# A change to a kernel

A Trainium2 kernel in Tile. Each change is traced through the code before it is run; then its result is given, and at the end why.

## The inputs

From the reference program:

~~~python
D_MODEL = 1024
BATCH = 1
SEQ = 256
DEPTH = 2
N_META = 16
N_A_LAYERS = DEPTH // 2
N_B_LAYERS = DEPTH - N_A_LAYERS
CONV_W = 3
N_HEADS = 8
QK_NOPE_DIM = 128
QK_ROPE_DIM = 64
V_DIM = 128
Q_RANK = 384
KV_RANK = 256
ROPE_THETA = 10000.0
Q_BLOCK = 128
N_GROUPS = 8
EXPERTS_PER_GROUP = 8
N_EXPERTS = N_GROUPS * EXPERTS_PER_GROUP
TOP_K_IN_GROUP = 2
D_EXPERT = 256
EXPERT_BLOCK = 128
NORM_EPS = 1e-6
MIX_WIDTH = 2 * D_MODEL
HEAD_DIM = 128
HGRN_WIDTH = MIX_WIDTH // 2
NSA_WIDTH = MIX_WIDTH - HGRN_WIDTH
HGRN_HEADS = HGRN_WIDTH // HEAD_DIM
NSA_HEADS = NSA_WIDTH // HEAD_DIM
NSA_KV_GROUPS = 2
NSA_HEADS_PER_GROUP = NSA_HEADS // NSA_KV_GROUPS
KV_WIDTH = NSA_KV_GROUPS * HEAD_DIM
N_BRANCHES = 3
HGRN_CHUNK = 64
CMP_BLOCK = 32
CMP_STRIDE = 16
SEL_BLOCK = 64
N_SELECT = 16
WINDOW = 512
ROPE_THETA_2 = 500000.0
ROT_DIM = HEAD_DIM // 4
FORCE_SCORE = 1e4
IN_COLS = sum(IN_SPLITS)
_drawn_inputs = setup_inputs
def setup_inputs(seed=0):
    out = dict(first_inputs(seed))
    for name, value in second_inputs(seed + 1).items():
        if name != "x":
            out[name + "_2"] = value
    return out
def setup_inputs(seed=0):
    import zlib
    import numpy as np
    out = dict(_drawn_inputs(seed))
    spreads = {}
    factors = {'kv_norm_g': 6.676,
     'ckv_norm_g': 6.503,
     'cq_norm_g': 8.0,
     'cmp_pos_k_2': 8.0,
     'cmp_b1_k_2': 64.0,
     'cmp_b1_v_2': 8.0}
    for name, (base, spread) in spreads.items():
        noise = np.random.default_rng([zlib.crc32(name.encode()), seed]).standard_normal(out[name].shape)
        drawn = base * np.exp(spread * noise) if base else spread * noise
        out[name] = __import__('jax').numpy.asarray(drawn.astype(out[name].dtype))
    for name, factor in factors.items():
        out[name] = (out[name] * factor).astype(out[name].dtype)
    return out
~~~

## The kernel

This version passes the check below. Parts that the changes do not touch are left out, as marked.

~~~python
from contextlib import ExitStack, contextmanager
from itertools import chain
import numpy as np
import concourse.bass as bass
import concourse.tile as tile
from concourse import mybir
from concourse.bass import ds
F32 = mybir.dt.float32
BF16 = mybir.dt.bfloat16
F32R = mybir.dt.float32r
I32 = mybir.dt.int32
U32 = mybir.dt.uint32
AF = mybir.ActivationFunctionType
ALU = mybir.AluOpType
AX = mybir.AxisListType
PSUM = bass.MemoryType.PSUM
D = 1024
KT = 8
S = 256
META = 16
T = META + S
TILES = ((0, 16), (16, 128), (144, 128))
NE = 64
FE = 256
CAP = 32
BIG = 512
MAXOV = 16
EPS = 1e-6
NEG = -1e30
WSLOT = KT * T
WBUFS = 20
LEVELS = (64, 32, 16, 8, 4, 2)
SPLITS = (("hq", 1024), ("hf", 1024), ("hi", 1024), ("hz", 1024), ("nq", 1024), ("kc", 256), ("vc", 256),
          ("ks", 256), ("vs", 256), ("kw", 256), ("vw", 256), ("ng", 24), ("nz", 1024))
OFF = {}
# ... lines 36 to 39 left out
def const_arrays():
# ... lines 41 to 48 left out
    c1["iota1"] = np.tile(np.arange(1, CAP + 1)[None], (128, 1))
    c1["emask"] = (p[:, None] // CAP == np.arange(4)[None])
    c1["pcol1"] = p[:, None] + np.ones((1, 1))
    c1["iota64"] = np.tile(np.arange(64)[None], (128, 1))
    c1["thr"] = np.tile(CAP * np.arange(1, 9)[None], (128, 1))
    ev, cv = np.meshgrid(np.arange(64), np.arange(1, 9), indexing="ij")
    c1["ovbase"] = np.tile((ev * BIG + cv * CAP).reshape(1, -1), (128, 1))
# ... lines 56 to 74 left out
    c2["cval"] = np.stack([(p >= 31), np.ones(128)], 1)
    half = 16
    inv = f(500000.0) ** (f(-2.0) * np.arange(half, dtype=f) / f(32))
    for nm, pos in (("b", np.arange(S)), ("c", np.minimum(16 * n + 31, S - 1))):
        ang = (pos.astype(f)[:, None] * inv[None, :]).astype(f)
# ... lines 80 to 100 left out
class Builder:
    def __init__(self, tc, a, out, lays, stop=None, dbg=None):
        self.tc, self.nc, self.a, self.out = tc, tc.nc, a, out
        self.lays = lays
        self.stop, self.dbg = stop, dbg
        self.ev = 0
    def wload(self, src, kt, cols):
        w = self.wp.tile([128, WSLOT], F32, name="w", tag="w")
        v = w[:, :kt * cols].rearrange("p (k c) -> p k c", k=kt)
        self.nc.sync.dma_start(out=v, in_=src.rearrange("(k p) c -> p k c", p=128))
        return v
    def wload_flat(self, src):
        w = self.wp.tile([128, WSLOT], F32, name="w", tag="w")[:, :KT * 256]
        self.nc.sync.dma_start(out=w, in_=src)
        return w
    def wload_four(self, src):
        w = self.wp.tile([128, WSLOT], F32, name="w", tag="w")[:, :KT * 256]
        self.nc.sync.dma_start(out=w.rearrange("p (e k m) -> p e k m", e=4, k=2), in_=src)
        return w
    def half(self, name, dt=F32):
        if name in self.halves:
            return self.halves.pop(name)
        w = self.wp.tile([128, WSLOT], dt, name=name, tag="w")
        self.halves[name] = w[:, 1024:2048]
        return w[:, :1024]
    def slot(self, name, n=T, dt=F32):
        w = self.wp.tile([128, WSLOT], dt, name=name, tag="w")
        return w[:, :KT * n].rearrange("p (k t) -> p k t", k=KT)
    def ahead(self, n):
        while self.plan_i < len(self.plan) and len(self.ready) < n:
            self.ready.append(self.plan[self.plan_i]())
            self.plan_i += 1
    def take(self):
        self.ahead(1)
        w = self.ready.pop(0)
        self.taken += 1
        self.ahead(self.depth)
        return w
    def make_plan(self):
        a, P = self.a, []
        kinds = self.kinds = {}
        def dense(src, c0, n, kind=self.split_w, g=None):
            k = src.shape[0] // 128
            P.append(lambda: self.wload(src[:, c0:c0 + n], k, n))
            kinds[len(P) - 1] = lambda w: kind(w, self.vec[g] if g else None)
        def moe(layer, following):
            for q in range(NE // 4):
                if q == NE // 4 - EARLY:
# ... lines 149 to 166 left out
        def first_mla():
            dense(a["w_dkv"], 0, 256, g="kv")
            dense(a["w_dq"][0], 0, 256, g="mix1")
        moe(0, first_mla)
        dense(a["w_dq"][0], 256, 128, g="mix1")
        dense(a["w_dkv"], 256, 64, self.split_rope, "kv")
        for src, i, n in (("ukv", 0, 1024), ("uq", 0, 384), ("uq", 1, 384), ("uq", 2, 384), ("ukv", 1, 1024), ("uq", 3, 384)):
            if src == "ukv":
                dense(a["w_ukv"], n * i, n, g="ckv")
            else:
                dense(a["w_uq"][0], n * i, n, self.split_heads, "cq0")
        for half in range(2):
            for g in range(2):
                dense(a["w_o"][0, 512 * half:512 * half + 512], 512 * g, 512)
        moe(1, lambda: [dense(a["w_in_2"][0], OFF["hq"] + c, 256) for c in (0, 256)])
        for l in range(2):
            for nm, c0, n in ORDER2[l == 0:]:
# ... lines 184 to 187 left out
                else:
                    for c in range(c0, c0 + n, 256):
                        dense(a["w_in_2"][l], OFF[nm] + c, 256)
            for half in range(2):
                for g in range(4):
                    s = a["w_out_2"][l, 1024 * half:1024 * half + 1024]
                    dense(s, 256 * g, 256)
        self.plan, self.plan_i, self.ready, self.halves = P, 0, [], {}
        self.taken, self.parts = 0, []
        self.depth = DEPTH['conv']
        self.nscr = (1, 6)
    def copy(self, out, in_, eng=None, scale=1.0):
        if eng is None:
            self.ev += 1
            eng = "av"[self.ev % 2]
        if eng == "a":
            f = AF.Copy if isinstance(scale, float) else AF.Identity
            self.nc.scalar.activation(out=out, in_=in_, func=f, scale=scale)
        elif isinstance(scale, float):
            self.nc.vector.tensor_copy(out, in_)
        else:
            self.nc.vector.tensor_scalar(out, in_, scale, None, op0=ALU.mult)
    def mm(self, out, lhsT, rhs, start, stop):
        self.nc.tensor.matmul(out, lhsT, rhs, start=start, stop=stop)
    def bank(self, tag="mm"):
        return self.pp.tile([128, 512], F32, name=tag, tag=tag, bufs=self.banks.get(tag))
    def banked(self, name, **tags):
        self.banks = tags
        return self.tc.tile_pool(name=name, bufs=1, space=PSUM)
    def split(self, x, hi, lo, g=None):
        nc = self.nc
        if g is None:
            nc.scalar.activation(out=hi, in_=x, func=AF.Copy)
            self.sub(lo, x, hi)
            return hi, lo
        for k in range(x.shape[1]):
            col, h = g[:, k:k + 1], hi[:, k].bitcast(F32)
            nc.scalar.activation(out=hi[:, k], in_=x[:, k], func=AF.Identity, scale=col)
            nc.vector.scalar_tensor_tensor(lo[:, k], x[:, k], col, h, op0=ALU.mult, op1=ALU.subtract)
        return hi, lo
    def sub(self, lo, x, hi):
        V, h = self.nc.vector, hi.bitcast(F32)
        if len(x.shape) == 3 and x.shape[1] * x.shape[2] >= 1024:
            m = (x.shape[1] + 1) // 2
            for k in (slice(0, m), slice(m, x.shape[1])):
                V.tensor_tensor(out=lo[:, k], in0=x[:, k], in1=h[:, k], op=ALU.subtract)
        else:
            V.tensor_tensor(out=lo, in0=x, in1=h, op=ALU.subtract)
    def presplit(self, n):
        while len(self.parts) < n and self.taken in self.kinds:
            f = self.kinds[self.taken]
            self.parts.append(f(self.take()))
    def take_split(self):
        self.presplit(2)
        return self.parts.pop(0)
    def split_w(self, w, g):
        K, n = w.shape[1], w.shape[2]
        return self.split(w, *[t[:, :K * n].rearrange("p (k c) -> p k c", k=K) for t in self.pair()], g)
    def pair(self):
        return [self.wp.tile([128, WSLOT], F32R, name="w" + x, tag="w") for x in "hl"]
    def split_heads(self, w, g):
        pair = [t[:, :3 * 384].rearrange("p (k c) -> p k c", k=3) for t in self.pair()]
        src = w.rearrange("p k (h c) -> p k h c", c=192)
        for lo, hi, o in ((0, 128, slice(0, 256)), (128, 192, slice(256, 384))):
            self.split(src[:, :, :, lo:hi], *[t[:, :, o].rearrange("p k (h c) -> p k h c", h=2) for t in pair], g)
        return pair
    def split_rope(self, w, g):
        pair = [self.half("wk", F32R).rearrange("p (k j c) -> p k j c", k=KT, j=2) for _ in range(2)]
        for k in range(KT):
            self.copy(w[:, k], w[:, k], "a", g[:, k:k + 1])
        for j in range(2):
            self.split(w, *[t[:, :, j] for t in pair])
        return [t.rearrange("p k j c -> p k (j c)") for t in pair]
    def dense(self, out, w, x, ws, xs=slice(None), start=True, stop=True):
        K = w[0].shape[1]
        for k in range(K):
            for a, (l, r) in enumerate(((w[0], x[0]), (w[0], x[1]), (w[1], x[0]))):
                self.mm(out, l[:, k, ws], r[:, k, xs], start and k == a == 0, stop and k == K - 1 and a == 2)
    def split_x(self, name, src, n, g=None, new=None):
        l, h = self.slot(name, n, F32R), self.slot(name + "h", n, F32R)
        for k in range(KT):
            x = src[:, k]
            if g is not None:
                x = new("nx", [128, n])
                self.nc.vector.tensor_scalar(x, src[:, k], g[:, k:k + 1], None, op0=ALU.mult)
            self.split(x, h[:, k], l[:, k])
        return h, l
    def sumsq(self, new, src, n, g=None):
        nc = self.nc
        acc, last = new("acc", [128, n]), []
        for k in range(KT):
            sq = acc if k == 0 else new("sq", [128, n])
            nc.scalar.activation(out=sq, in_=src[:, k], func=AF.Square, scale=1.0 if g is None else g[:, k:k + 1])
            if k >= KT - 2:
                last.append(sq)
            elif k:
                nc.vector.tensor_add(acc, acc, sq)
        return [acc] + last
    def total(self, terms, n, tag="mm"):
        ps = self.bank(tag)
        for i, t in enumerate(terms):
            self.mm(ps[:, :n], self.ones, t, i == 0, i == len(terms) - 1)
        return ps[:, :n]
    def column(self, row, tiles, pool, name):
        c = pool.tile([128, len(tiles)], F32, name=name, tag=name)
        p = self.bank()
        for i, (t0, n) in enumerate(tiles):
            self.mm(p[:n, i:i + 1], row[:, t0:t0 + n], self.ident[:, 0:1], True, True)
        for i, (t0, n) in enumerate(tiles):
            self.nc.vector.tensor_copy(c[:n, i:i + 1], p[:n, i:i + 1])
        return c
    def scratch(self, pool):
        def maker(tag, bufs):
            return lambda name, shape: pool.tile(shape, F32, name=name, tag=tag, bufs=bufs)
        return maker("big", self.nscr[0]), maker("small", self.nscr[1])
    def rsqrt(self, new, ss, dim, r=None):
        nc, V = self.nc, self.nc.vector
        sh = list(ss.shape)
        ms = new("ms", sh)
        V.tensor_scalar(ms, ss, 1.0 / dim, EPS, op0=ALU.mult, op1=ALU.add)
        r = new("rstd", sh) if r is None else r
        nc.scalar.activation(out=r, in_=ss, func=AF.Ln, scale=1.0 / dim, bias=self.eps[:sh[0]])
        nc.scalar.activation(out=r, in_=r, func=AF.Exp, scale=-0.5)
        V.tensor_mul(ms, ms, r)
        V.scalar_tensor_tensor(ms, ms, -0.5, r, op0=ALU.mult, op1=ALU.mult)
        V.scalar_tensor_tensor(r, ms, 1.5, r, op0=ALU.add, op1=ALU.mult)
        return r
    @contextmanager
    def in_order(self, *engines, after=False):
        traced = self.nc.cur_bb.bb.instructions
        n = len(traced)
        yield
        for e in engines:
            last = [i for i in traced[:n] if i.engine == e.engine][-1:] if after else []
            mine = last + [i for i in traced[n:] if i.engine == e.engine]
            for a, b in zip(mine, mine[1:]):
                self.tc.add_manual_dep(b, a.name, mybir.DependencyInfo(
                    mybir.DependencyClass.NoSync, mybir.DependencyReason.DATA), reason="in_order")
    def exp_ln(self):
        self.tc.keep_in_program_order(self.nc.scalar.preload_act_table_set("natural_log_exp_and_others"))
    def mark(self, label):
        if MARKS is not None:
            MARKS.append((int(self.nc.get_next_instruction_name().split("-")[1]), label))
    def dump(self, name, ap):
        if self.dbg and name in self.dbg:
            self.nc.sync.dma_start(out=self.dbg[name], in_=ap)
    def build(self):
        nc, tc, a = self.nc, self.tc, self.a
        with ExitStack() as st:
# ... lines 337 to 339 left out
            self.wp = st.enter_context(tc.tile_pool(name="wp", bufs=WBUFS))
            with ExitStack() as s1:
                self.start(st, s1)
                self.conv()
                self.dump("h1", self.hT)
                if self.stop == "conv":
                    return
                self.moe(0)
                self.dump("h2", self.hT)
                if self.stop == "moe0":
                    return
                self.mla()
                self.dump("h3", self.hT)
                if self.stop == "mla":
                    return
                self.moe(1)
                self.dump("h4", self.hT)
                if self.stop == "moe1":
                    return
            self.block2()
    def load_consts(self, pool, i):
        c = pool.tile([128, self.a[f"const{i}"].shape[1]], F32, name=f"const{i}")
        self.nc.sync.dma_start(out=c, in_=self.a[f"const{i}"])
        self.c.update({k: c[:, o:o + n] for k, (o, n) in self.lays[i].items()})
    def start(self, st, s1):
        nc, tc, a = self.nc, self.tc, self.a
        self.kp = kp = st.enter_context(tc.tile_pool(name="kp", bufs=1))
        self.cp = cp = s1.enter_context(tc.tile_pool(name="c1", bufs=1))
        self.c, self.vec = {}, {}
        self.mark("load")
        self.exp_ln()
        self.hT = self.slot("hT")
        with self.banked("ldp", mm=4) as self.pp:
            xs = []
            for i, (t0, n) in enumerate(TILES):
                x = self.half("x")
                nc.sync.dma_start(out=x[:n], in_=a["meta_tokens"] if i == 0 else a["x"][0, t0 - META:t0 - META + n])
                xs.append(x[:n])
# ... lines 378 to 380 left out
            self.eps = kp.tile([128, 1], F32, name="eps")
            nc.vector.memset(self.eps, EPS)
            self.three = kp.tile([128, 1], F32, name="three")
            nc.vector.memset(self.three, 1.5)
            self.load_vectors(0, (
                ("mix", a["norm_mix_g"]), ("ffn", a["norm_ffn_g"]), ("conv", a["conv_w"][0, :, 0, :]),
                ("kv", a["kv_norm_g"]), ("fin", a["final_norm_g"]), ("ckv", a["ckv_norm_g"]), ("cq", a["cq_norm_g"])))
            self.ahead(self.depth)
# ... lines 389 to 393 left out
    def load_vectors(self, i, table):
        nc = self.nc
        raw = self.cp.tile([128, 128], F32, name="raw", tag="raw")
        cols = self.kp.tile([128, 128], F32, name=f"vec{i}")
        o = 0
        for name, v in table:
            L = v.shape[0] if len(v.shape) == 2 else 1
# ... lines 401 to 409 left out
    def start_more(self):
# ... lines 411 to 415 left out
        for l in range(2):
            self.gpk.append(cp.tile([128, KT], F32, name=f"gpk{l}"))
            nc.sync.dma_start(out=self.gpk[l], in_=a["norm_ffn_g"][l].rearrange("(p k) -> p k", k=KT))
        self.gg = self.kp.tile([128, KT], F32, name="gg")
# ... lines 420 to 422 left out
        self.ones16 = cp.tile([128, 128], BF16, name="ones16")
        nc.gpsimd.tensor_copy(self.ones16, self.ones)
        self.before16 = cp.tile([128, 128], BF16, name="before16")
        nc.gpsimd.tensor_copy(self.before16, self.c["before"])
    def only2(self, hT):
        nc, tc = self.nc, self.tc
        with ExitStack() as st:
            self.make_plan()
            self.wp = st.enter_context(tc.tile_pool(name="wp", bufs=WBUFS))
# ... lines 432 to 440 left out
    def add_h(self, k, ps, t0=0):
        self.nc.vector.tensor_add(self.hT[:, k, t0:], self.hT[:, k, t0:], ps)
    def conv(self):
        nc, tc, a = self.nc, self.tc, self.a
        V = nc.vector
        self.mark("conv")
        with tc.tile_pool(name="cv", bufs=1) as cp, self.banked("cvp", mm=5, lg=1, tp=2) as self.pp:
            new = self.scratch(cp)[1]
            hn = self.split_x("hn", self.hT, T, self.vec["mix0"], new)
            self.presplit(2)
            cw = [self.vec[f"conv{s}"] for s in range(3)]
            r, r2 = [cp.tile([128, T], F32, name=nm) for nm in ("r", "r2")]
            yh, yl = self.slot("yh", T, F32R), self.slot("yl", T, F32R)
            for g in range(4):
                if g == 1:
                    self.start_more()
                cs = cp.tile([128, 2, T], F32, name="cs", bufs=2)
                z = cp.tile([128, 2, T + 2], F32, name="z", bufs=2)
# ... lines 459 to 490 left out
    def router(self, layer, new, lgt, tpt):
        nc, V, a = self.nc, self.nc.vector, self.a
        self.layer = layer
        self.tiles = TILES[layer:]
# ... lines 495 to 497 left out
        rt = self.cp.tile([128, KT, 72], F32, name="rt", tag="rt")
        nc.scalar.dma_start(out=rt[:, :, 0:8], in_=a["w_grp"][layer].rearrange("(k p) e -> p k e", p=128))
        nc.scalar.dma_start(out=rt[:, :, 8:72], in_=a["w_exp"][layer].rearrange("(k p) e -> p k e", p=128))
        with self.in_order(V, after=True):
            V.tensor_tensor(out=rt, in0=rt, in1=g[:, :, None].to_broadcast([128, KT, 72]), op=ALU.mult)
        self.hp = [[self.half("hp0" if n < 128 else "hp", F32R).rearrange("t (k p) -> t k p", k=KT) for _ in "hl"]
                   for _, n in self.tiles]
        if b0 == 0:
# ... lines 506 to 525 left out
        lgs = self.cp.tile([72, T], F32, name="lgs", tag="lgs")[:, :nT]
        self.copy(lgs, lg[:72, :nT], "a")
        pl = self.bank(tpt)
        self.L = self.cp.tile([128, 3, 72], F32, name="L", tag="L")
# ... lines 530 to 534 left out
        self.ssum = self.cp.tile([128, 3], F32, name="ssum", tag="ssum")
# ... lines 536 to 544 left out
    def by_tile(self, out, p, n):
        nt, first = len(self.tiles), int(self.b0 == 0)
        if first:
            self.nc.vector.tensor_copy(out[:META, 0], p[:META, 0:n])
        self.nc.vector.tensor_copy(out[:, first:nt], p[:, n * first:n * nt].rearrange("p (i c) -> p i c", c=n))
    def token_major(self, quarter, tag="mm"):
        nc, rest = self.nc, []
        for i, (t0, n) in enumerate(self.tiles):
            p = self.bank(tag)
            for q in range(2):
                nc.tensor.transpose(p[:n, 128 * q:128 * q + 128], self.hT[:, 2 * quarter + q, t0:t0 + n], self.ident)
            hi, lo = [t[:n, :, 32 * quarter:32 * quarter + 32].rearrange("t k p -> t p k") for t in self.hp[i]]
            x = p[:n, :256].rearrange("t (p k) -> t p k", k=8)
            nc.scalar.activation(out=hi, in_=x, func=AF.Copy)
            rest.append(lambda lo=lo, x=x, hi=hi: nc.vector.tensor_tensor(out=lo, in0=x, in1=hi.bitcast(F32), op=ALU.subtract))
        return rest
    def route(self, mp, rp):
        nc, c = self.nc, self.c
        V = nc.vector
        def tl(name, shape, dt=F32):
            p = mp if name in ("cm", "code", "counts", "wt", "g5") else rp
            return p.tile(shape, dt, name=name, tag=name)
        with self.in_order(nc.tensor):
            with self.in_order(V):
                chosen = self.choose(mp, tl)
        return chosen[-1], lambda: self.weigh(tl, *chosen[:-1])
    def keep_busy(self, n):
        p = self.bank("idle")
        for i in range(n):
            self.nc.tensor.transpose(p[:, 128 * (i % 4):128 * (i % 4) + 128], self.ident, self.ident)
    def choose(self, mp, tl):
        nc, c = self.nc, self.c
        V = nc.vector
        tiles, b0, nt, nT = self.tiles, self.b0, len(self.tiles), self.nT
        first = int(tiles[0][1] < 128)
        L = self.L[:, :nt]
# ... lines 581 to 589 left out
        V.tensor_copy(gf, gi[:, :, 0:1])
        oh = tl("oh", [128, nt, 8])
        i64 = c["iota64"]
        V.tensor_tensor(out=oh, in0=i64[:, None, 0:8].to_broadcast([128, nt, 8]),
                        in1=gf.to_broadcast([128, nt, 8]), op=ALU.is_equal)
        tmp = tl("tmp8", [128, nt, 8, 8])
        V.tensor_tensor(out=tmp, in0=L[:, :, 8:72].rearrange("p i (g e) -> p i e g", g=8),
                        in1=oh[:, :, None, :].to_broadcast([128, nt, 8, 8]), op=ALU.mult)
        ein = tl("ein", [128, nt, 8])
        V.tensor_reduce(out=ein, in_=tmp, axis=AX.X, op=ALU.add)
# ... lines 600 to 627 left out
    def weigh(self, tl, oh2, asg, cm, L, gm, em):
        nc, c = self.nc, self.c
        V = nc.vector
        tiles, nt, i64 = self.tiles, len(self.tiles), c["iota64"]
# ... lines 632 to 670 left out
    def select(self, mp, j):
        nt = len(self.tiles)
        sel = mp.tile([128, nt, 8 * CAP], F32R, name="sel", bufs=2)
        sh = [128, nt, 8, CAP]
        self.nc.vector.tensor_tensor(out=sel.rearrange("p i (e c) -> p i e c", e=8),
                                     in0=self.cm[:, :, 8 * j:8 * j + 8, None].to_broadcast(sh),
                                     in1=self.c["iota1"][:, None, None, :].to_broadcast(sh), op=ALU.is_equal)
        return sel
    def overflow(self, mp, counts):
        nc, c = self.nc, self.c
        V = nc.vector
        big = self.slot("ovl", 256).rearrange("p k t -> p (k t)")
        fl, rk, scr = [big[:, 512 * i:512 * i + 512] for i in range(3)]
        fl = fl.rearrange("p (e c) -> p e c", e=NE)
# ... lines 685 to 689 left out
        cnt = mp.tile([1, 1], I32, name="cnt")
        V.tensor_copy(cnt, rk[0:1, NE * 8 - 1:NE * 8])
        V.scalar_tensor_tensor(fl2, rk, c["pcol1"], fl2, op0=ALU.is_equal, op1=ALU.mult)
        ov = mp.tile([128, 2], F32, name="ov")
# ... lines 694 to 702 left out
        ovb = mp.tile([128, MAXOV], F32, name="ovb")
        V.tensor_copy(ovb, p[:, :MAXOV])
        ove = mp.tile([1, MAXOV], I32, name="ove")
        V.tensor_copy(ove, p[0:1, MAXOV:2 * MAXOV])
        return cnt, ovb, ove
    def gather(self, sel, nE, tag="pa", eng=None):
        M = CAP * nE
        xg = self.slot("xg", M)
        kb = 2 if nE > 1 else KT
        for k0 in range(0, KT, kb):
            self.gather2(xg, k0, kb, sel, M, tag, eng)
        return xg
    def gather2(self, xg, k0, kb, sel, M, tag, eng):
        p = self.bank(tag)
        for k in range(k0, k0 + kb):
            pairs = [(i, a) for i in range(len(self.tiles)) for a in range(2)]
            for i, a in pairs:
                self.mm(p[:, M * (k - k0):M * (k - k0) + M], self.hp[i][a][:, k], sel[:, i],
                        (i, a) == pairs[0], (i, a) == pairs[-1])
        for k in range(k0, k0 + kb):
            self.copy(xg[:, k], p[:, M * (k - k0):M * (k - k0) + M], eng, self.gpk[self.layer][:, k:k + 1])
    def enter(self, sel, take):
        xg, ws, pg = self.slot("xg", 8 * CAP), take(), self.bank("pg")
        for i in range(KT // 2 + 1):
            if i < KT // 2:
                self.gather2(xg, 2 * i, 2, sel, 8 * CAP, "pa", "a")
            for k in range(2):
                for e in range(4 if i else 0):
                    r = CAP * e
                    self.mm(pg[r:r + CAP, :256], xg[:, 2 * i - 2 + k, r:r + CAP], ws[i - 1][:, 512 * e + 256 * k:512 * e + 256 * k + 256],
                            i == 1 and k == 0, i == KT // 2 and k == 1)
        return xg, pg
    def gate_up(self, mp, xg, o, rcol, take, nE, pg=None):
        nc = self.nc
        M = CAP * nE
        first = int(pg is not None)
        pg = pg if first else self.bank("pg")
        for j in range(first, 2):
            ws = take()
            for k in range(KT):
                for e in range(nE):
                    r = CAP * e
                    self.mm(pg[r:r + CAP, 256 * j:256 * j + 256], xg[:, k, o + r:o + r + CAP], ws[e][:, 256 * k:256 * k + 256],
                            k == 0, k == KT - 1)
        sg = mp.tile([128, 256], F32, name="sg", tag="sg", bufs=2)
        nc.scalar.activation(out=sg[:M], in_=pg[:M, :256], func=AF.Silu, scale=rcol[:M])
        nc.vector.tensor_tensor(out=sg[:M], in0=sg[:M], in1=pg[:M, 256:], op=ALU.mult)
        return sg
    def down(self, mp, sg, selT, gcol, take, nE, by_expert=False):
        nc = self.nc
        M = CAP * nE
        pt = self.bank("pt")
        for c in range(2):
            nc.tensor.transpose(pt[:, M * c:M * c + M], sg[:M, 128 * c:128 * c + 128], self.ident[:M, :M])
        st = mp.tile([128, 2, 128], F32, name="st", tag="st", bufs=2)
        self.copy(st[:, :, :M], pt[:, :2 * M].rearrange("p (c m) -> p c m", c=2), "v")
        pd = [self.bank("pd") for _ in range(2)]
        ws = take()
        order = [(h, c, e) for h in range(2) for c in range(2) for e in range(nE)]
        if by_expert:
            order.sort(key=lambda x: x[2])
        for h, c, e in order:
            self.mm(pd[h][CAP * e:CAP * e + CAP], st[:, c, CAP * e:CAP * e + CAP], ws[e][:, c, 512 * h:512 * h + 512],
                    c == 0, c == 1)
        if nE > 1:
            oh, ol = [self.half("o", F32R) for _ in "hl"]
        else:
            oh, ol = [self.slot("o1" + x, 128, F32R).rearrange("p k c -> p (k c)") for x in "hl"]
        for h in range(2):
            d = slice(512 * h, 512 * h + 512)
            nc.scalar.activation(out=oh[:M, d], in_=pd[h][:M], func=AF.Identity, scale=gcol[:M])
            nc.vector.scalar_tensor_tensor(ol[:M, d], pd[h][:M], gcol[:M], oh[:M, d].bitcast(F32), op0=ALU.mult, op1=ALU.subtract)
        for k in range(KT):
            p = self.bank("pc")
            for a, o in enumerate((oh, ol)):
                self.mm(p[:, :self.nT], o[:M, 128 * k:128 * k + 128], selT, a == 0, a == 1)
            self.add_h(k, p[:, :self.nT], self.b0)
    def moe(self, layer):
        self.mark(f"route{layer}")
        self.depth = DEPTH["moe"] + layer
        self.ahead(self.depth)
        nc, tc, c = self.nc, self.tc, self.c
        V = nc.vector
        with tc.tile_pool(name="mo", bufs=1) as mp:
            NQ = NE // 4
            four = lambda: [self.take() for _ in range(4)]
            with ExitStack() as st:
                with tc.tile_pool(name="rt", bufs=1) as rp:
                    with self.banked("mop", mm=6, idle=1) as self.pp:
                        sel, weigh = self.route(mp, rp)
                    self.mark(f"experts{layer}")
                    self.pp = st.enter_context(self.banked("moq", pa=2, pg=1, pt=1, pd=2, pc=2))
                    self.depth = DEPTH["experts"]
                    with self.in_order(nc.tensor, after=True):
                        xg, pg = self.enter(sel, four)
                    with self.in_order(V, after=True):
                        code, counts = weigh()
                mq = st.enter_context(tc.tile_pool(name="me", bufs=1))
                with self.in_order(nc.scalar, V, after=True):
                    to = self.slots4(mq, sel, 0)
                for q in range(NQ):
                    last = q == NQ - 1
                    if last:
                        self.depth = DEPTH["over"]
                    with self.in_order(nc.scalar, V, after=True):
                        if q % 2 and not last:
                            sel = self.select(mp, (q + 1) // 2)
                        if not last:
                            nto = self.slots4(mq, sel, q + 1)
                        sg = self.gate_up(mq, xg, 128 * (q % 2), to[2], four, 4, None if q else pg)
                        if last:
                            self.exp_ln()
                        if q % 2 and not last:
                            xg = self.gather(sel, 8)
                        self.down(mq, sg, *to[:2], four, 4, last)
                        to = nto
                    if q == NQ - EARLY - 1:
                        self.presplit(2)
                    if q == 1:
                        over = self.overflow(mq, counts)
                    if q == NQ // 2 - 2:
                        self.depth = DEPTH["mid"]
                    if q == NQ // 2 - 1:
                        self.mark(f"over{layer}")
                        self.overflown(mq, layer, code, over)
                        self.depth = DEPTH["experts"]
                        self.mark(f"experts{layer}b")
    def to_slots(self, mp, sel, m, weigh, cols):
        nc, n = self.nc, self.nT
        p = self.bank("pt")
        for i, (t0, nt) in enumerate(self.tiles):
            o = t0 - self.b0
            nc.tensor.transpose(p[:m, o:o + nt], sel[:nt, i].bitcast(F32), self.ident[:nt, :nt])
        weigh(p[:m, T:T + cols])
        s = mp.tile([128, n], F32R, name="selT", bufs=2)
        self.copy(s[:m], p[:m, :n], "a")
        return s[:m], p[:m, T:T + cols]
    def slots4(self, mp, sel, q):
        V = self.nc.vector
        sel = sel[:, :, 128 * (q % 2):128 * (q % 2) + 128]
        def weigh(out):
            for i, (t0, n) in enumerate(self.tiles):
                self.mm(out, sel[:n, i].bitcast(F32), self.g5[:n, i, q], i == 0, i == len(self.tiles) - 1)
        s, w = self.to_slots(mp, sel, 128, weigh, 5)
        g = mp.tile([128, 6], F32, name="gcol", bufs=3)
        V.scalar_tensor_tensor(g[:, 2:6], w[:, 0:4], 1.0, self.c["emask"], op0=ALU.mult, op1=ALU.mult, accum_out=g[:, 0:1])
        V.tensor_copy(g[:, 1:2], w[:, 4:5])
        return s, g[:, 0:1], g[:, 1:2]
    def overflown(self, mp, layer, code, over):
        nc, tc, c = self.nc, self.tc, self.c
        V = nc.vector
        cnt, ovb, ove = over
        nt = len(self.tiles)
        n = nc.values_load(cnt[0:1, 0:1], min_val=0, max_val=MAXOV)
        with tc.For_i(0, n, 1) as it:
            e = nc.sync.value_load(ove[0:1, ds(it, 1)], min_val=0, max_val=NE - 1)
            base = mp.tile([128, 1], F32, name="base")
            V.tensor_copy(base, ovb[:, ds(it, 1)])
            sel = mp.tile([128, nt, CAP], F32R, name="selo")
            V.tensor_tensor(out=sel, in0=self.cm[:, :, 0:CAP], in1=self.cm[:, :, 0:CAP], op=ALU.not_equal)
            parts = [mp.tile([128, nt, CAP], F32, name=f"selo{j}") for j in (1, 2)]
# ... lines 864 to 872 left out
            def weigh(out):
                for i, (t0, m) in enumerate(self.tiles):
                    for j, s in enumerate(parts):
                        self.mm(out[:, 0:1], s[:m, i], self.wt[:m, i, j:j + 1], i == j == 0, i == nt - 1 and j == 1)
                for i, (t0, m) in enumerate(self.tiles):
                    self.mm(out[:, 1:2], sel[:m, i].bitcast(F32), self.wt[:m, i, 2:3], i == 0, i == nt - 1)
            selT, w = self.to_slots(mp, sel, CAP, weigh, 2)
            g = mp.tile([128, 2], F32, name="gcolo")
# ... lines 881 to 883 left out
    def mla(self):
        nc, tc, c = self.nc, self.tc, self.c
        V = nc.vector
        self.mark("mla")
        self.depth = DEPTH["mla"]
        self.nscr = (1, 6)
        with tc.tile_pool(name="ml", bufs=1) as mp, self.banked("mlp", mm=2, A=3, T=2, O=1) as self.pp:
# ... lines 891 to 895 left out
            row = lambda nm: mp.tile([128, T], F32, name=nm)
            r, r2 = row("r"), row("r2")
            c128 = lambda m: slice(128 * m, 128 * m + 128)
            def latent(name, hl, K, cols, t0=0):
                h, l = hl[:, 0], hl[:, 1]
                n = T - t0
                terms, m = [], 0
# ... lines 903 to 919 left out
                return (h, l), f
            two = lambda name, K, n=T: self.slot(name, n, F32R)[:, :2 * K].rearrange("p (i k) t -> p i k t", i=2)
            ckv, rk = latent("ckv", two("ckv", 2), 2, (2,))
            cq, rq = latent("cq", two("cq", 3, S), 3, (2, 1), META)
# ... lines 924 to 926 left out
            kr = mp.tile([128, 1, T], F32, name="kr")
            V.tensor_mul(kr[:, 0], p[:, :T], r)
            self.rope_a(mp, kr, 1, 0)
            rkc = self.column(rk, TILES, mp, "rkc")
            kn = self.slot("kn")
            v = [mp.tile([16, D], F32, name="v0")] + [self.half("v") for _ in range(2)]
            qn = self.slot("qn", S)
            qr = mp.tile([128, 4, S], F32, name="qr")
            oT = self.slot("oT", S, F32R)
            oh = self.slot("oh", S, F32R)
            self.mark("mla_attn")
            def ukv(g):
# ... lines 939 to 952 left out
            def uq(g):
                w = self.take_split()
                for j in range(3):
                    p = self.bank()
                    self.dense(p[:, :S], w, cq, c128(j))
                    V.tensor_mul(qn[:, 2 * g + j] if j < 2 else qr[:, g], p[:, :S], rq)
                    yield
                self.rope_a(mp, qr[:, g:g + 1], 1, META)
                yield
            def wo(half):
                for c in range(2):
                    w = self.take_split()
                    for j in range(4):
                        p = self.bank()
                        self.dense(p[:, :S], w, [t[:, 4 * half:4 * half + 4] for t in (oh, oT)], c128(j))
                        self.add_h(4 * c + j, p[:, :S], META)
                        yield
            def scores(h):
                ro = 64 * (h % 2)
                ps = [self.bank("A"), self.bank("A")]
                out = []
                for i, (t0, n) in enumerate(TILES[1:]):
                    ke = t0 + n
                    p = ps[i][:, :ke]
                    self.mm(p, qn[:, h, t0 - META:t0 - META + n], kn[:, h, :ke], True, False)
                    self.mm(p, qr[ro:ro + 64, h // 2, t0 - META:t0 - META + n], kr[ro:ro + 64, 0, :ke], False, True)
                    out.append(self.softmax(mp, p, c["mask"][:n, 144 - t0:144 - t0 + ke], sc, n, ke))
                return out
            def attend(h, prs):
                ptA, ptB = self.bank("T"), self.bank("T")
                for i, (t0, n) in enumerate(TILES[1:]):
                    pr, sm = prs[i]
                    rc = mp.tile([128, 1], F32, name="rc", bufs=4)
# ... lines 986 to 993 left out
                sB = mp.tile([128, 384], F32, name="sB", bufs=2)
# ... lines 995 to 997 left out
            def pv(h, sA, sB):
                po = self.bank("O")
                hs = slice(128 * h, 128 * h + 128)
                self.mm(po[:, :S], v[0][:, hs], sA, True, False)
                self.mm(po[:, :S], v[1][:, hs], sB[:, :256], False, False)
                self.mm(po[:, 128:S], v[2][:, hs], sB[:, 256:], False, True)
                nc.scalar.activation(out=oh[:, h], in_=po[:, :S], func=AF.Copy)
                V.tensor_tensor(out=oT[:, h], in0=po[:, :S], in1=oh[:, h].bitcast(F32), op=ALU.subtract)
            for g in (ukv(0), uq(0)):
                for _ in g:
# ... lines 1008 to 1034 left out
    def softmax(self, mp, s, mask, sc, n, m):
        nc = self.nc
        small = self.scratch(mp)[1]
        t = small("sm_t", [128, T])
        mx = mp.tile([128, 1], F32, name="sm_m", tag="sm_m", bufs=6)
        nc.vector.tensor_tensor_reduce(out=t[:n, :m], in0=s, in1=mask, scale=-sc, scalar=3e38, op0=ALU.add,
                                       op1=ALU.min, accum_out=mx[:n])
        pr = small("sm_p", [128, T])
        sm = mp.tile([128, 1], F32, name="sm_s", tag="sm_s", bufs=6)
        nc.scalar.activation(out=pr[:n, :m], in_=t[:n, :m], func=AF.Exp, scale=-1.0, bias=mx[:n], accum_out=sm[:n])
        return pr[:n, :m], sm[:n]
    def rope_a(self, mp, x, n, t0):
        V, c = self.nc.vector, self.c
        m = T - t0
        for i in range(n):
            p = self.bank()
            self.mm(p[:, :m], c["perm"], x[:, i], True, True)
            t = self.scratch(mp)[1]("ropet", [128, m])
            V.tensor_mul(t, p[:, :m], c["sina"][:, t0:])
            V.tensor_mul(x[:, i], x[:, i], c["cosa"][:, t0:])
            V.tensor_add(x[:, i], x[:, i], t)
    def act_tile(self, name):
        return self.slot(name, S)
    def scaled(self, out, p, r):
        self.nc.vector.tensor_tensor(out=out, in0=p, in1=r[:, None, :].to_broadcast(list(p.shape)), op=ALU.mult)
    def proj_f(self, n, fn, tag="mm"):
        for c in range(0, n, 256):
            w = self.take_split()
            p = self.bank(tag)
            for j in range(2):
                self.dense(p[:, S * j:S * j + S], w, self.xn, slice(128 * j, 128 * j + 128))
            fn(c // 128, p.rearrange("p (j t) -> p j t", j=2))
            yield
    def proj_t(self, n, fn):
        for c in range(0, n, 256):
            w = self.take_split()
            p = self.bank()
            for b in range(2):
                self.dense(p[:, 256 * b:256 * b + 256], self.xn, w, slice(128 * b, 128 * b + 128))
            fn(c, p.rearrange("p (b c) -> p b c", b=2))
            yield
    def block2(self):
        nc, tc, a = self.nc, self.tc, self.a
        with ExitStack() as st:
            cp = self.bp = st.enter_context(tc.tile_pool(name="c2", bufs=1))
            self.load_consts(cp, 2)
            self.nscr = (2, 6)
            for l in range(2):
                self.layer2(l)
    def lower_bounds(self, cp):
        nc, V = self.nc, self.nc.vector
        t = lambda n: cp.tile([128, KT], F32, name=n)
# ... lines 1087 to 1110 left out
    def layer2(self, l):
        nc, tc, a, c = self.nc, self.tc, self.a, self.c
        V = nc.vector
        self.depth = DEPTH["b2"]
        with tc.tile_pool(name="b2", bufs=1) as mp, self.banked("b2p", mm=2, A=3, T=2, O=1) as self.pp:
            tl = lambda n, sh, **k: mp.tile(sh, F32, name=n, tag=n, **k)
# ... lines 1117 to 1136 left out
            else:
                x2 = self.x2
                xg, yg, yf, r = self.parted
                with self.in_order(nc.scalar):
                    self.presplit(1)
                    xl, xh = self.slot("xn", S, F32R), self.slot("xnh", S, F32R)
                    for k in range(KT):
                        V.tensor_mul(yg[:, k], yg[:, k], r)
# ... lines 1145 to 1190 left out
            def run(*gens):
                for g in gens:
                    for _ in g:
                        pass
            def weave(main, fill, n=1):
                for _ in main:
                    for _ in range(n):
                        next(fill, None)
            def by_tokens(out, p):
                for b in range(2):
                    self.copy(out[:, b], p[:, b], None, rc[:, b:b + 1])
            pf = lambda o: self.proj_f(512, lambda m, p: forget(m + o, p))
            pq = lambda o: self.proj_f(512, lambda m, p: self.scaled(q[:, m + o:m + o + 2], p, R))
            hi = self.act_tile("hi").rearrange("p k t -> p (k t)").rearrange("p (b c) -> p b c", b=2)
            oh = self.act_tile("oh")
            first = self.proj_f(512, lambda m, p: self.copy(q[:, m:m + 2], p))
            next(first)
# ... lines 1208 to 1216 left out
            fill = chain(pf(4), pq(4), self.proj_t(1024, lambda o, p: by_tokens(hi[:, :, o:o + 256], p)))
            weave(self.hgrn(mp, 0, lf, kk, q, hi, oh, gout), fill)
            run(fill)
            if l == 0:
# ... lines 1221 to 1224 left out
            kcat = tl("kcat", [128, 2, 528])
            kv4 = self.slot("kv4", 256)
            vs, vw, *kc = [kv4[:, 2 * i:2 * i + 2] for i in range(4)]
            vcmp = tl("vcmp", [16, 2, 128])
# ... lines 1229 to 1233 left out
            def turned(out, p):
                t = big("ropeb", [32, 2, S])
                V.stream_shuffle(out=t, in_=p[:32], mask=[(i + 16) % 32 for i in range(32)])
                self.scaled(out, p, rcos)
                V.tensor_tensor(out=t, in0=t, in1=bc(rsin, S), op=ALU.mult)
                V.tensor_add(out[:32], out[:32], t)
# ... lines 1240 to 1255 left out
            def gates():
                with self.in_order(nc.scalar, V, after=True):
                    w = self.split(wng, *[mp.tile([128, KT, 24], F32R, name="wng" + x) for x in "hl"])
# ... lines 1259 to 1279 left out
            def mixed():
                for s in (d, g, d, ck, g, d, ck, d, g, ck, cv, d, ck, cv, d, cv, d, cv):
                    next(s, None)
                    if s is d:
                        yield
            fill = mixed()
            weave(self.hgrn(mp, 1, lf, kk, q, hi, oh, gout), fill)
            run(fill)
            self.mark(f"cmp{l}")
# ... lines 1289 to 1293 left out
            def gate_h():
                zsh, zsl = self.slot("zsh", S, F32R), self.slot("zsl", S, F32R)
                for z in (zh, zn):
                    nc.scalar.activation(out=z, in_=z, func=AF.Silu)
                self.exp_ln()
                for k in range(KT):
                    V.tensor_mul(zh[:, k], zh[:, k], oh[:, k])
                    self.split(zh[:, k], zsh[:, k], zsl[:, k])
                yield from out_half((zsh, zsl), lambda g, p: self.copy(y[g], p))
            def out_half(z, fn):
                for g in range(4):
                    w = self.take_split()
                    p = self.bank()
                    for j in range(2):
                        self.dense(p[:, 256 * j:256 * j + 256], *((z, w) if l else (w, z)), slice(128 * j, 128 * j + 128))
                    fn(g, p.rearrange("p (j t) -> p j t", j=2))
                    yield
# ... lines 1311 to 1315 left out
            self.mark(f"out{l}")
            znh, znl = self.slot("znh", S, F32R), self.slot("znl", S, F32R)
            for k in range(KT):
                V.tensor_mul(zn[:, k], zn[:, k], on[:, k])
                self.split(zn[:, k], znh[:, k], znl[:, k])
            if l == 0:
# ... lines 1322 to 1327 left out
                def add(g, p):
                    V.tensor_add(y[g], y[g], p)
                    for k in (2 * g, 2 * g + 1):
                        nc.scalar.activation(out=yg[:, k], in_=yf[:, k], func=AF.Identity, scale=gy[:, k:k + 1])
                run(out_half((znh, znl), add))
                r = self.rsqrt(small, self.total(self.sumsq(small, yf, S), S), D, self.bp.tile([128, S], F32, name="rpost"))
                self.parted = xg, yg, yf, r
                return
            grow = self.half("grow")
            for h in range(2):
                p = self.bank("A")
# ... lines 1339 to 1350 left out
            def add(g, p):
                V.tensor_add(y[g], y[g], p)
                for b in range(2):
                    nc.scalar.activation(out=small("sq", [128, S]), in_=y[g][:, b], func=AF.Square, accum_out=ss[:, b, g:g + 1])
                V.tensor_tensor(out=y[g], in0=y[g], in1=grow[:, None, 256 * g:256 * g + 256].to_broadcast([128, 2, 256]),
                                        op=ALU.mult)
# ... lines 1357 to 1365 left out
    def rope_b(self, mp, x, cos, sin, n, m):
        V = self.nc.vector
        t = self.scratch(mp)[0]("ropeb", [32, n, m])
        V.stream_shuffle(out=t, in_=x, mask=[(i + 16) % 32 for i in range(32)])
        V.tensor_tensor(out=t, in0=t, in1=sin, op=ALU.mult)
        V.tensor_tensor(out=x, in0=x, in1=cos, op=ALU.mult)
        V.tensor_add(x, x, t)
    def compress(self, mp, kv, cw):
# ... lines 1374 to 1377 left out
        posT = mp.tile([128, 32], F32, name="posT", tag="posT", bufs=2)
        self.copy(posT, p[:, :32])
        F = self.half("F").rearrange("p (l g n) -> p l g n", l=32, g=2)
# ... lines 1381 to 1394 left out
        part = mp.tile([128, 128], F32, name="cpart", tag="cpart", bufs=2)
# ... lines 1396 to 1398 left out
        nb = mp.tile([128, 1], F32, name="nb1", tag="nb1", bufs=2)
        V.tensor_scalar(nb, b1, -1.0, None, op0=ALU.mult)
        e = mp.tile([128, 32], F32, name="ce", tag="ce", bufs=2)
# ... lines 1402 to 1407 left out
    def hgrn(self, mp, g, lf, kk, q, hi, z, gout):
        nc, V, c = self.nc, self.nc.vector, self.c
        tl = lambda n, sh, **k: mp.tile(sh, F32, name=n, tag=n, **k)
# ... lines 1411 to 1415 left out
        AT = self.wp.tile([128, WSLOT], F32, name="AT", tag="w")[:, :1536].rearrange("p (i h t) -> p i h t", i=3, h=4)
        blocks = lambda x: [x[:, :, 128:256], x[:, :, 0:128]]
        fl = lambda x: x.rearrange("p h t -> p (h t)")
        K0, K1 = [self.half("qk").rearrange("p (h t) -> p h t", h=4) for _ in range(2)]
        nc.scalar.activation(out=fl(K0), in_=fl(kg), func=AF.Exp, scale=-1.0)
        V.tensor_tensor(out=fl(kg), in0=fl(kg), in1=b, op=ALU.add)
# ... lines 1422 to 1432 left out
        def scale(L):
            E = self.half("qk")
# ... lines 1435 to 1495 left out
    def nsa(self, mp, nq, kcat, vcmp, vs, vw, ga, on):
        nc, V, c = self.nc, self.nc.vector, self.c
        tl = lambda n, sh, **k: mp.tile(sh, F32, name=n, tag=n, **k)
        big, small = self.scratch(mp)
        sc = 128 ** -0.5
        def scores(h):
            g, out = h // 4, []
            sm, mx = tl("nsm", [128, 2, 3], bufs=2), tl("nmx", [128, 2, 3], bufs=2)
            for b in range(2):
# ... lines 1505 to 1511 left out
                P = []
# ... lines 1513 to 1517 left out
                    nc.scalar.activation(out=t, in_=t, func=AF.Exp, scale=-1.0, bias=mx[:, b, br:br + 1],
                                         accum_out=sm[:, b, br:br + 1])
                    P.append(t)
                out.append(P)
            V.tensor_scalar(sm, sm, 1e-30, None, op0=ALU.max)
            V.reciprocal(out=sm, in_=sm)
            V.tensor_mul(sm, sm, ga[:, :, 3 * h:3 * h + 3])
            for b in range(2):
                for br in range(3):
                    self.copy(out[b][br], out[b][br], "v" if br == 2 else "a", sm[:, b, br:br + 1])
            return out
        def attend(h, Ps):
            g = h // 4
            pS, pW = self.bank("T"), self.bank("T")
            for b, P in enumerate(Ps):
                nc.tensor.transpose((pS, pW)[b][:16, 384:512], P[0], self.ident)
                for br, pt in ((1, pS), (2, pW)):
                    for j in range(b + 1):
                        nc.tensor.transpose(pt[:, 128 * b + 128 * j:128 * b + 128 * j + 128],
                                            P[br][:, 128 * j:128 * j + 128], self.ident)
            tc_, tS, tW = small("ntc", [16, S]), big("ntS", [128, 384]), big("ntW", [128, 384])
            self.copy(tS, pS[:, :384], "a")
            self.copy(tW, pW[:, :384], "a")
            for b, pt in enumerate((pS, pW)):
                self.copy(tc_[:, 128 * b:128 * b + 128], pt[:16, 384:512], "a")
            return tc_, tS, tW
        def pv(h, tc_, tS, tW):
            g = h // 4
            po = self.bank("O")
            vg = slice(128 * g, 128 * g + 128)
            self.mm(po[:, :S], vcmp[:, g], tc_, True, False)
            for v, t, last in ((vs, tS, False), (vw, tW, True)):
                self.mm(po[:, :S], v[:, 0, vg], t[:, :S], False, False)
                self.mm(po[:, 128:S], v[:, 1, vg], t[:, S:], False, last)
            self.copy(on[:, h], po[:, :S])
        pr = scores(0)
        yield
        for h in range(8):
            nxt = scores(h + 1) if h < 7 else None
            yield
            t = attend(h, pr)
            yield
            pv(h, *t)
            pr = nxt
ORDER2 = (("hq", 0, 512), ("hf", 0, 512), ("hf", 512, 512), ("hq", 512, 512), ("hi", 0, 1024), ("kc", 0, 256), ("vc", 0, 256),
          ("ks", 0, 256), ("cmpk", 0, 0), ("kw", 0, 256), ("vs", 0, 256), ("cmpv", 0, 0), ("vw", 0, 256),
          ("nq", 0, 1024), ("hz", 0, 1024), ("nz", 0, 1024))
EARLY = 2
DEPTH = {"conv": 5, "over": 7, "moe": 14, "experts": 8, "mid": 8, "mla": 3, "b2": 2}
MANUAL = False
MARKS = None
INS = ['x', 'meta_tokens', 'norm_mix_g', 'norm_ffn_g', 'conv_w_in', 'conv_w', 'conv_w_out', 'kv_norm_g', 'w_dkv',
       'ckv_norm_g', 'w_ukv', 'w_dq', 'cq_norm_g', 'w_uq', 'w_o', 'w_grp', 'w_exp', 'w_gate', 'w_up', 'w_down',
       'final_norm_g', 'pre_norm_2', 'post_norm_2', 'w_in_2', 'hgrn_lb_logits_2', 'hgrn_out_norm_2',
       'cmp_pos_k_2', 'cmp_w1_k_2', 'cmp_b1_k_2', 'cmp_w2_k_2', 'cmp_pos_v_2', 'cmp_w1_v_2', 'cmp_b1_v_2',
       'cmp_w2_v_2', 'w_out_2']
def kernel(**inputs):
    import concourse.bacc as _bacc
    import concourse.tile as _tile
    from concourse.bass_utils import run_bass_kernel_spmd as _run
    tables = const_arrays()
    host = {n: np.ascontiguousarray(inputs[n]) for n in INS}
    host.update({f"const{i}": t for i, (t, _) in enumerate(tables)})
    nc = _bacc.Bacc("TRN2", target_bir_lowering=False, num_devices=1)
    arrays, aps = {}, {}
    for n, v in host.items():
        arrays[f"in_{n}_dram"] = v
        aps[n] = nc.dram_tensor(f"in_{n}_dram", v.shape, mybir.dt.from_np(v.dtype), kind="ExternalInput").ap()
    out = nc.dram_tensor("out_0_dram", (S, D), F32, kind="ExternalOutput").ap()
    with _tile.TileContext(nc) as tc:
        Builder(tc, aps, out, [lay for _, lay in tables]).build()
    r = _run(nc, [arrays], core_ids=[0])
    return np.asarray(r.results[0]["out_0_dram"]).reshape(1, S, D)
~~~

## The check

Each version is built for the chip and then run in the instruction-level simulator with its race detector on. The run must end, and the outputs must be finite and agree with the reference within bounds. A version can fail by a data race, a semaphore race, a deadlock, NaN or inf, wrong values, a read of memory that it has not written, or a refusal by the build. The simulator fills memory that was never written with NaN and refuses most reads of bytes that still belong to an earlier tile. Tile gives a tile its slot at its first write; tiles of one tag take their slots in the order in which the code first writes them, while other ready work may be reordered; a deadlock over slots is found when the kernel is built. The race detector takes semaphore waits and drains, with what follows from them, as order. Queue order serves between TensorE's matmuls and transposes, except in the row-tile case below; on another engine it does not order a compute instruction's write after an earlier compute instruction's read, whatever the distance. It also counts as data races, when nothing orders them, two engines on one PSUM bank and 32-partition quadrant, reads included; two matmuls from different row tiles of one tiling mode into one bank and quadrant; and two Pool instructions in which different Q7 cores both read or both write the same 16 partitions, the cores being counted from each operand's start partition. A wait on an engine's compute instruction covers its earlier compute instructions. Most reads of SBUF or PSUM bytes last written under another tensor's name are refused, padding included.

## Change 1, to the kernel above

~~~diff
--- before.py
+++ after.py
@@ -1563,7 +1563,7 @@
           ("ks", 0, 256), ("cmpk", 0, 0), ("kw", 0, 256), ("vs", 0, 256), ("cmpv", 0, 0), ("vw", 0, 256),
           ("nq", 0, 1024), ("hz", 0, 1024), ("nz", 0, 1024))
 EARLY = 2
-DEPTH = {"conv": 5, "over": 7, "moe": 14, "experts": 8, "mid": 8, "mla": 3, "b2": 2}
+DEPTH = {"conv": 5, "over": 7, "moe": 14, "experts": 8, "mid": 11, "mla": 3, "b2": 2}
 MANUAL = False
 MARKS = None
 INS = ['x', 'meta_tokens', 'norm_mix_g', 'norm_ffn_g', 'conv_w_in', 'conv_w', 'conv_w_out', 'kv_norm_g', 'w_dkv',
~~~

### Trace

1. The diff has one hunk. `DEPTH["mid"]` goes from 8 to 11. It touches only how many prefetched weight tiles sit in `self.ready`, all of tag `w` in pool `wp` with `WBUFS = 20` slots. No bank, shape, index or tile size changes, and SBUF space stays the same.

2. Where does the value act? `if q == NQ // 2 - 2: self.depth = DEPTH["mid"]` with NQ = 16 sets it after the body of q = 6. After q = 7 and `overflown`, `self.depth = DEPTH["experts"]` restores 8. So `take()` refills to 11 in q = 7, and the loop runs with 11 tiles waiting.

3. Which `w` tiles live throughout? `hT` holds one. In `router`, `self.half("hp0" if n < 128 else "hp", F32R)` is called twice per tile, so the pair shares one slot: three slots in layer 0 and two in layer 1. One `xg` is live. That is 5 in layer 0 and 4 in layer 1. `ovl` comes from `overflow` at q = 1; only `cnt`, `ovb` and `ove` leave it, and they are in `mq`.

4. q = 7, gate weights. Entry: 8 ready. First take: pop to 7, then `self.ahead(self.depth)` loads four, giving 1 in hand + 11 ready. The second and third leave 2 + 11 and 3 + 11. The fourth leaves 4 + 11 = 15. With the 5 of step 3 this is 20. Does the last load have a slot? Nineteen tiles are live before it, so slot 20 is available once q = 6's tiles are released. Their last accesses all precede it in code.

5. q = 7, up weights. The gate matmuls are written before the second `ws = take()`, so those four can be released. Again 4 + 11 + 5 = 20. The waiting loads depend only on earlier matmuls, and the matmuls do not depend on later loads.

6. q = 7, `xg = self.gather(sel, 8)`. It follows the last read of the old `xg` in `gate_up`. Live then: `hT`, three `hp`, 11 ready, new `xg` = 16. `down` takes four: 4 + 11 + 5 = 20 again. `self.half("o", F32R)` is first written after all `pd` matmuls read `ws`, so it makes 16 + 1 = 17. Both halves share that slot. `in_order(nc.scalar, V, after=True)` only chains instructions in code order, so it adds no backward edge.

7. `overflown` at layer 0. Held across the loop: `hT`, three `hp`, the `xg` for q = 8 and 9, 11 ready = 16. Four slots are free, against seven before. Lines 881 to 883, which call the gather and expert work, are left out, as are 864 to 872. From the helpers with nE = 1, the tiles are one `xg`, one tile each for gate, up and down, then `o1h` and `o1l`. Could six tiles in four slots lock? With all three weights loaded beside it, `xg` makes four. `o1h` and `o1l` are first written after the `pd` matmuls, when `xg`, gate, up and down have all been read for the last time. Peak 4, exactly the free number. `selo`, its parts, `base`, `gcolo` and `selT` are in `mq`.

8. Could the 11 loaded tiles be changed before use? They are held by later readers in q = 8, so the loop cannot take their slots. Loading order follows `self.plan[self.plan_i]()`, and `ready.pop(0)` is still first in, first out, so the same weights reach the same expert.

9. After the loop at depth 8: q = 8 takes four from 11, leaving 10, 9, 8, then 7 refilled to 8. The surplus drains, and 4 + 8 + 5 = 17. At q = 13 `presplit(2)` sees depth 8 as before; the change does not reach it.

10. Layer 1 has one slot fewer held: peak 19, and five free at the loop. As a comparison of counts, `DEPTH["moe"]` of 14 and 15 gives 14 + 1 + 3 + 1 = 19 and 15 + 1 + 2 + 1 = 19. A persistent slot in unprinted lines would push layer 0 to 21, but none is printed.

11. DMA safety: the Trainium skill's page on DMA says that only the full semaphore count means data landed. The loads are the same `dma_start` to tiles whose waits Tile generates. More of them in flight changes no wait by hand.

12. Weighing: no value, bank or dtype path is altered. The sole candidate is a slot deadlock at build in layer 0, in q = 7 or in the overflow loop. Both counts reach exactly 20 of 20, closed by `WBUFS = 20` and by the gate, up and down matmuls preceding the next allocation. The riskiest access is the load of the fourth take in q = 7. The forecast is a pass, with residual risk in the omitted loop lines.

Verdict before the run: it passes the check (chance of passing: 75 in 100).

### Result

The version deadlocked.

~~~text
DeadlockException: Deadlock detected!
Tile xg_3320 (needed by I-3267, BassTileLoopBlock from kernel.py::857) is waiting for a slot of tag 'w' of pool 'wp' (bufs=20); only 16 of that tag's slots are held (by hT_65, hp0_1089, hp_1090, hp_1091, w_3043, w_3045, w_3047, w_3081, w_3083, w_3085, w_3087, w_3192, w_3194, w_3196, w_3198, xg_3124), but this control-flow block can't start until as many are free as its body uses.
If the tiles on a line above must be live at the same time, raise bufs= for their tag or give some of them another tag.
  line 1587, in kernel: with _tile.TileContext(nc) as tc:
~~~

## Why change 1 failed

Another version passed the same check. Against the failing version:

~~~diff
--- before.py
+++ after.py
@@ -764,10 +764,7 @@
         for h, c, e in order:
             self.mm(pd[h][CAP * e:CAP * e + CAP], st[:, c, CAP * e:CAP * e + CAP], ws[e][:, c, 512 * h:512 * h + 512],
                     c == 0, c == 1)
-        if nE > 1:
-            oh, ol = [self.half("o", F32R) for _ in "hl"]
-        else:
-            oh, ol = [self.slot("o1" + x, 128, F32R).rearrange("p k c -> p (k c)") for x in "hl"]
+        oh, ol = [self.half("o" if nE > 1 else "o1", F32R) for _ in "hl"]
         for h in range(2):
             d = slice(512 * h, 512 * h + 512)
             nc.scalar.activation(out=oh[:M, d], in_=pd[h][:M], func=AF.Identity, scale=gcol[:M])
@@ -1563,7 +1560,7 @@
           ("ks", 0, 256), ("cmpk", 0, 0), ("kw", 0, 256), ("vs", 0, 256), ("cmpv", 0, 0), ("vw", 0, 256),
           ("nq", 0, 1024), ("hz", 0, 1024), ("nz", 0, 1024))
 EARLY = 2
-DEPTH = {"conv": 5, "over": 7, "moe": 14, "experts": 8, "mid": 11, "mla": 3, "b2": 2}
+DEPTH = {"conv": 5, "over": 7, "moe": 15, "experts": 8, "mid": 10, "mla": 3, "b2": 2}
 MANUAL = False
 MARKS = None
 INS = ['x', 'meta_tokens', 'norm_mix_g', 'norm_ffn_g', 'conv_w_in', 'conv_w', 'conv_w_out', 'kv_norm_g', 'w_dkv',
~~~

The message stops the `tc.For_i(0, n, 1)` block of `overflown` in pool `wp`. Sixteen of the 20 slots of tag `w` are held: `hT_65`, three `hp` tiles, `xg_3124` and eleven `w` tiles. The eleven are `"mid": 11`, refilled by `take()` in q = 7 and read only by later expert blocks. The loop cannot start, and the code that would consume them first writes its `pg` tile after the loop's, in the order that tiles of one tag keep, so nothing frees a slot.

The rule comes from the message, which says of this control-flow block that it can't start until as many slots are free as its body uses. Four are free. The helpers called with nE = 1 need `xg`, likely three weight tiles, and `o1h` and `o1l`, each a whole slot: six if all are counted. The call itself is left out, so the exact demand is not printed. At `"mid": 8` thirteen were held and seven were free, which protected the same lines.

The repair works on both sides. `self.half("o1", ...)` puts the pair in one slot, lowering the likely demand to five, and `"mid": 10` leaves five free. That is a cure: demand now fits. The diff also raises `"moe"` from 14 to 15, but `self.depth = DEPTH["experts"]` replaces that value before the expert loop, so it plays no part at this block. Either change alone is not run; by the six-tile count neither would suffice, since each leaves the need one above the free slots.

On a chip. The build stops while the instructions are being ordered, so no program exists and nothing reaches a chip.

The trace in hindsight. Step 7 went wrong. It counted the four free slots correctly, and the six tiles, then closed with "Peak 4, exactly the free number". That assumed, unchecked, that the block may start on its peak with reuse inside the body, so that `o1h` and `o1l` take slots freed by `xg` and the weights. The message requires the slots free before the block starts, and rejected four.

The printed code had the figures: `self.slot("o1" + x, 128, F32R)` twice, one `self.slot("xg", M)`, and separate `take()` calls in `gate_up` and `down`, against 20 − 16.

Step 10 counts layer 1 correctly but does not set its five free slots against the body's six tiles, where they would also fall short (not run, since the build stopped first). Step 12 relied on the matmuls preceding the next allocation, which is the same assumption. The straight-line counts of steps 4 to 6, 20 at most, are not contradicted by the message.

To carry over. When a prefetch depth is raised across a Tile loop block, compare the slots left free at its entry with all the tiles of that tag that its body first writes, and do not rely on the peak after reuse inside the body.
